# Adaptive-norm encoder step with gating unit, window pooling and feed-forward layers

A Trainium2 kernel in Tile, and a series of changes to it. Each change is traced through the code, then its result is given.

The kernel carries 1024 prompt columns and 32 sample columns, in three column tiles, through a gating unit, a pooling stage and two feed-forward layers whose norms are modulated by the conditions. Weights arrive through `stream`: `issue()` loads ahead into three `raw` tiles, and `stream_step` takes the items strictly by `state["next"]`, splitting each weight into a high and a low F32R part. The parts sit in sixteen numbered slots, ten tiles of tag `W` and six slices of one large tile of tag `R`; the sixteen early `ada` pieces use the same slots as F32 staging. TensorE forms three products per term in PSUM, and ScalarE and VectorE split operands and accumulate into `acc`. Tile sets the semaphores and hands out slots, and tag `R`, with `bufs=1`, passes from F32 staging to F32R weights, to hidden activations of `take_hid` and to the sums of `combos`.

## The inputs

The reference program's inputs, by name, type and shape:

~~~text
x_prompt: float32 [1, 1024, 1024]
x_sample: float32 [1, 32, 1024]
cache_pool: float32 [1, 1, 15, 1024]
c_prompt: float32 [1, 1024]
c_sample: float32 [1, 1024]
g_norm: float32 [2, 4, 1024]
w_ada: float32 [2, 1024, 6144]
b_ada: float32 [2, 6144]
sgu_w_in: float32 [1, 1024, 4096]
sgu_g_v: float32 [1, 2048]
sgu_w_s: float32 [1, 8, 128, 128]
sgu_b_s: float32 [1, 8, 128]
sgu_w_out: float32 [1, 2048, 1024]
pool_w_grp: float32 [1, 4, 256, 256]
pool_scale: float32 [1, 1024]
ffn_w_up: float32 [2, 1024, 4096]
ffn_w_down: float32 [2, 4096, 1024]
~~~

## The kernel

This version passes the check below. Parts that the changes do not touch are left out, as marked.

~~~python
from collections import deque
from contextlib import ExitStack
import concourse.bass as bass
import concourse.tile as tile
from concourse import mybir
from concourse.masks import make_identity
from concourse._compat import with_exitstack
F32 = mybir.dt.float32
F32R = mybir.dt.float32r
AF = mybir.ActivationFunctionType
ALU = mybir.AluOpType
AX = mybir.AxisListType
P = 128
D = 1024
KB = D // P
SEQ = 1024
DEC = 32
SGU = 2048
FF = 4096
EPS = 1e-6
HALO = 16
NV = 2
TILES = [(0, 384, 0), (384, 384, 0), (768, 256, DEC)]
NT = len(TILES)
W_SLOTS = 16
LENT = 6
RAW_SLOTS = 3
WINDOWS = (2, 4, 8, 16)
# ... lines 29 to 54 left out
):
# ... lines 56 to 59 left out
    def tick(us):
        time["pe"] += us
        time["dve"] = max(time["dve"], time["pe"] - 4.0)
    def on_dve(op, fixed, rate):
        def run(out, *args, **kw):
            n = 1
            for k in out.shape[1:]:
                n *= k
            time["dve"] += fixed + n / rate
            return op(out, *args, **kw)
        return run
# ... lines 71 to 74 left out
    def pool(name, **kw):
        return ctx.enter_context(tc.tile_pool(name=name, bufs=1, reuse_waits="tile", **kw))
    const = pool("const")
    work = pool("work")
    psum = pool("psum", space=bass.MemoryType.PSUM)
    dram = pool("dram", space=bass.MemoryType.DRAM)
# ... lines 81 to 83 left out
    ]
    hh = [None] * NT
    hl = [None] * NT
    acc = [const.tile([P, KB, HALO + n], F32, name=f"acc{t}") for t, n in enumerate(ncol)]
    xd = [dram.tile([P, KB, n], F32, name=f"xd{t}") for t, n in enumerate(ncol)]
    vd = dram.tile([SEQ + DEC, SGU], F32, name="vd")
    LAST = [(0, 0, P), (P, 0, P), (ncol[-1] - P, P - DEC, DEC)]
    xtd = dram.tile([32, 4, KB, ncol[-1]], F32, name="xtd")
    ident = const.tile([P, P], F32, name="ident")
    make_identity(nc, ident)
    onesr = const.tile([P, P], F32R, name="ones")
    ones = onesr.bitcast(F32)
    quad = const.tile([P, 32], F32, name="quad")
# ... lines 97 to 99 left out
    part = const.tile([P, 4, NV, 8], F32, name="part")
    inv = const.tile([P, 32], F32, name="inv")
    epsT = const.tile([P, 1], F32, name="eps")
# ... lines 103 to 105 left out
    def A(t, kb, c0=0, w=None):
        w = ncol[t] - c0 if w is None else w
        return acc[t][:, kb, HALO + c0 : HALO + c0 + w]
    def room(part, t, name, dtype=F32):
        return work.tile([P, KB, ncol[t]], dtype, tag=f"h{part}{t}", bufs=1, name=name)
    def ps_up(name):
        return psum.tile([P, 512], F32, tag="pu", bufs=2, name=name)
    def ps_dn(name):
        return psum.tile([P, 512], F32, tag="pd", bufs=3, name=name)
    def ps_ms(name):
        return psum.tile([P, 512], F32, tag="pm", bufs=3, name=name)
    def t_m(name):
        return work.tile([P, 384], F32, tag="m", bufs=3, name=name)
    def t_c(name):
        return work.tile([P, 384], F32, tag="c", bufs=3, name=name)
    def t_hid(kind, name, dtype=F32R):
        return work.tile([P, 384], dtype, tag="h" + kind, bufs=5, name=name)
    def t_st(name):
        return work.tile([P, 4], F32, tag="st", bufs=6, name=name)
    junk1 = t_st("junk")[:, 0:1]
    def t_x(name, shape):
        return work.tile(shape, F32, tag="x3", bufs=3, name=name)
    def t_raw(name):
        return work.tile([P, 1024], F32, tag="raw", bufs=RAW_SLOTS, name=name)
    one = t_hid("h", "one", F32)
    nc.vector.memset(one[:, :P], 1.0)
    nc.vector.tensor_copy(onesr, one[:, :P])
    rows = [
        [(g_norm.rearrange("l f (k p) -> (l f k) p", p=P), 64)],
        [(b_ada.rearrange("l (k p) -> (l k) p", p=P), 96)],
        [
            (c_prompt.rearrange("o (k p) -> (o k) p", p=P), 8),
            (c_sample.rearrange("o (k p) -> (o k) p", p=P), 8),
            (pool_scale.rearrange("o (k p) -> (o k) p", p=P), 8),
            (sgu_g_v.rearrange("o (k p) -> (o k) p", p=P), 16),
        ],
    ]
    vec_rows = [t_hid("l", f"row{i}", F32) for i in range(3)]
    vecs = [
        const.tile([P, sum(k for _, k in parts)], F32, name=f"vec{i}")
        for i, parts in enumerate(rows)
    ]
    def load_vectors(queue, i, part):
        at = sum(k for _, k in rows[i][: part.start])
        for ap, k in rows[i][part]:
            queue.dma_start(vec_rows[i][at : at + k, :P], ap)
            at += k
    csil = const.tile([P, KB, NV], F32, name="csil")
    csil32 = work.tile([P, NV, 256], F32, tag="aa", bufs=2, name="csil32").rearrange(
        "p v (k m) -> p (v k) m", m=32
    )[:, 0:KB, :]
    nc.vector.memset(csil32, 0.0)
    def bring(func):
        act(out=junk1, in_=epsT, func=func)
    def turn_conditions():
        raw = vec_rows[2]
        act(out=raw[0:16, P : 2 * P], in_=raw[0:16, :P], func=AF.Silu)
        pt = ps_ms("csilT")
        nc.tensor.transpose(pt[:, 0:16], raw[0:16, P : 2 * P], ident[0:16, 0:16])
        nc.vector.tensor_copy(csil, pt[:, 0:16].rearrange("p (v k) -> p k v", v=NV))
        nc.vector.tensor_copy(csil32[:, :, 0:NV], csil)
    def turn_vectors():
        for raw, v in zip(vec_rows, vecs):
            n = v.shape[1]
            pt = ps_ms("rowT")
            nc.tensor.transpose(pt[:, :n], raw[:n, :P], ident[:n, :n])
            nc.vector.tensor_copy(v, pt[:, :n])
    gT = vecs[0]
    bT = vecs[1]
    pscale = vecs[2][:, 16:24]
    gvT = vecs[2][:, 24:40]
    def g_of(l, f):
        return gT[:, (l * 4 + f) * 8 : (l * 4 + f) * 8 + 8]
    mod = const.tile([P, 2, 48, NV], F32, name="mod")
    sums = mod[:, 1].rearrange("p k v -> p (k v)")
    ssx = sums[:, 0:9]
    ssqv = sums[:, 16:52].rearrange("p (b q) -> p b q", q=4)
    rms = sums[:, 52:70].rearrange("p (b q) -> p b q", q=2)
    nc.vector.memset(ssx, 1.0)
    coef = const.tile([P, 2, 4, NV, 8], F32, name="coef")
    stream = []
    witem = {}
    def add_w(key, ap, shape, kind="w"):
        stream.append((kind, key, ap, shape))
    def add_ada(l, j):
        sl, q = j // 2, j % 2
        ada_last[(l, sl)] = len(stream)
        stream.append(
            (
                "ada",
                (l, sl, q),
                w_ada[l][q * 512 : (q + 1) * 512, sl * 256 : (sl + 1) * 256].rearrange(
                    "(k p) f -> p k f", p=P
                ),
                (4, 256),
            )
        )
    ada_last = {}
    slots = deque(range(LENT - W_SLOTS, LENT))
    slots.rotate(LENT + 4)
    lent = {"left": LENT, "called": False}
    held = {}
    ring = []
    def w_tile(name, key=None):
        i = slots.popleft()
        if key is None:
            slots.append(i)
        else:
            held.setdefault(key, []).append(i)
        if i < 0:
            dtype = F32 if key is None else F32R
            return work.tile([P, 1024], dtype, tag="W", bufs=W_SLOTS - LENT, name=name)
        dtype = F32 if key is None else F32R
        if ring[:1] != [dtype]:
            ring[:] = dtype, work.tile([P, LENT * 1024], dtype, tag="R", bufs=1, name=f"ring{len(ring)}")
        return ring[1][:, i * 1024 : (i + 1) * 1024]
    def w_free(key):
        for i in held.pop(key):
            if i >= 0 and lent["called"]:
                lent["left"] -= 1
            else:
                slots.append(i)
    def w_call():
        lent["called"] = True
        for i in [i for i in slots if i >= 0]:
            slots.remove(i)
            lent["left"] -= 1
    def add_wide(l, j):
        sl, q = j // 4, j % 4
        ada_last[(l, 2 * sl)] = ada_last[(l, 2 * sl + 1)] = len(stream)
        stream.append(
            (
                "wide",
                (l, sl, q),
                w_ada[l][q * 256 : (q + 1) * 256, sl * 512 : (sl + 1) * 512].rearrange(
                    "(k p) f -> p k f", p=P
                ),
                (2, 512),
            )
        )
    def add_x(b):
        if b < 8:
            ap = x_prompt[0, b * P : (b + 1) * P, :]
        else:
            ap = x_sample[0]
        stream.append(("x", b, ap, None))
    def v_item(p, q):
        return (
            ("v", p, q),
            sgu_w_in[0][q * 256 : (q + 1) * 256, SGU + p * 512 : SGU + (p + 1) * 512].rearrange(
                "(k p) f -> p k f", p=P
            ),
            (2, 512),
        )
    def w_vpiece(p):
        for q in range(4):
            add_w(*v_item(p, q))
    def w_groups(n):
        gs, _ = mixes[n]
        for g in gs:
            for k in range(2):
                f = 2 * g + k
                add_w(
                    ("u", n, g, k),
                    sgu_w_in[0][:, f * P : (f + 1) * P].rearrange("(k p) f -> p k f", p=P),
                    (8, P),
                )
        for q in range(2):
            for g in gs:
                add_w(
                    ("o", n, g, q),
                    sgu_w_out[0][g * 256 : (g + 1) * 256, q * 512 : (q + 1) * 512].rearrange(
                        "(k p) d -> p k d", p=P
                    ),
                    (2, 512),
                )
    def w_chunk(n):
        l, c, tiles, m = passes[n]
        for j in range(4 * m):
            f = 4 * c + j
            add_w(
                ("up", n, j),
                ffn_w_up[l][:, f * P : (f + 1) * P].rearrange("(k p) f -> p k f", p=P),
                (8, P),
                ("one", "two")[j % 2] if tiles == PAIR else "w",
            )
        w = 256 // m
        for q in range(4 * m):
            add_w(
                ("dn", n, q),
                ffn_w_down[l][c * 512 : (c + m) * 512, q * w : (q + 1) * w].rearrange(
                    "(j p) d -> p j d", p=P
                ),
                (4 * m, w),
            )
    every = list(range(NT))
    PAIR = every[:2]
    passes = [(0, 0, [0], 2), (0, 2, [0], 1)]
    passes += [(0, c, [1], 1) for c in range(3)]
    passes += [(0, c, PAIR, 1) for c in range(3, 8)]
    passes += [(0, c, [NT - 1], 2) for c in (0, 2, 4, 6)]
    passes += [(1, 0, [0], 2)]
    passes += [(1, c, [1], 1) for c in range(2)]
    passes += [(1, c, PAIR, 1) for c in range(2, 8)]
    passes += [(1, c, [NT - 1], 2) for c in (0, 2, 4, 6)]
    LEND_AT = ("up", 0, 0)
    rest = []
    def some_ada(n):
        for _ in range(min(n, len(rest))):
            add, l, j = rest.pop(0)
            add(l, j)
    for b in range(3):
        add_x(b)
    for q in range(4):
        for j in (8 + 2 * q, 9 + 2 * q, 2 * q, 2 * q + 1):
            add_ada(0, j)
        add_w(*v_item(0, q))
        if q == 0:
            for b in range(3, 6):
                add_x(b)
    first_ada = len(stream)
    for q in range(4):
        add_w(*v_item(1, q))
        if q < 3:
            add_x(6 + q)
    rest += [(add_ada, 0, j) for j in range(16, 40)] + [(add_wide, 0, j) for j in range(40, 48)]
    some_ada(8)
    for p in range(2, 4):
        w_vpiece(p)
        some_ada(8)
    rest += [(add_wide, 1, j) for j in (*range(8, 16), *range(8), *range(16, 48))]
    mixes = [((0, 1), every), ((2, 3), every), ((4, 5), every[:1]), ((6, 7), every[:1])]
    mixes += [((4, 5), every[1:]), ((6, 7), every[1:])]
    for n in range(len(mixes)):
        w_groups(n)
        if n < 2:
            some_ada(8)
    for n, (l, c, tiles, m) in enumerate(passes):
        w_chunk(n)
        if tiles == PAIR:
            some_ada((5, 2)[l])
        elif l == 0 and tiles != [NT - 1] and c > 0:
            some_ada(c + 1 if tiles == [1] else 2)
    some_ada(99)
    worder = [s[1] for s in stream if s[0] in ("w", "one", "two")]
    wpos = {k: i for i, k in enumerate(worder)}
    for _, key, _, _ in [s for s in stream if s[0] == "two"]:
        for x in ("A1", "A22", "S31", "S24"):
            wpos[("up", key[1], key[2] // 2, x)] = wpos[key]
    raws = {}
    loads = {}
    state = {"issued": 0, "next": 0, "raw": 0, "used": 0, "folds": 0}
    deferred = []
    def in_raw(k):
        kind, key = stream[k][:2]
        return kind != "x" and not (kind == "ada" and k < first_ada)
    x_rows = [
        room("h", t, f"x_rows{t}")
        .rearrange("p k n -> p (k n)")
        .rearrange("p (b k n) -> p b k n", k=KB, n=P if t < NT - 1 else 32)
        for t in range(NT)
    ]
    junk = room("l", NT - 1, "xsq")
    def issue():
        while state["issued"] < len(stream):
            k = state["issued"]
            kind, key, ap, shape = stream[k]
            if in_raw(k):
                if state["raw"] == RAW_SLOTS:
                    return
                state["raw"] += 1
                r = t_raw(f"raw{k}")
            elif kind == "x":
                r = x_rows[min(key // 3, NT - 1)]
                r = r[:, key % 3] if key < 6 else r
            else:
                r = w_tile(f"raw{k}")
            if kind == "x" and key < 6:
                i = nc.sync.dma_start(r, ap.rearrange("t (k n) -> t k n", n=P))
            elif kind == "x":
                for j in range(ap.shape[0] // 32):
                    for a in range(4):
                        i = nc.sync.dma_start(
                            r[32 * a : 32 * a + 32, 4 * (key - 6) + j],
                            ap[32 * j : 32 * j + 32].rearrange("s (k a m) -> s a k m", a=4, m=32)[:, a],
                        )
            else:
                i = nc.sync.dma_start(r.rearrange("p (a b) -> p a b", a=shape[0]), ap)
            raws[k] = r
            loads[key] = i.ins
            state["issued"] += 1
    def w_pair(key, w=1024):
        names = ["_".join(map(str, (x, *key))) for x in ("wh", "wl")]
        if w == 512:
            x = w_tile(names[0], key)
            witem[key] = x[:, :512], x[:, 512:]
        else:
            witem[key] = tuple(w_tile(x, key) for x in names)
        return witem[key]
    def w_split(key, r, w=1024):
        wh, wl = w_pair(key, w)
        act(out=wh, in_=r, func=AF.Copy)
        tt(out=wl, in0=r, in1=wh.bitcast(F32), op=ALU.subtract)
    def quads(n, j, r1, r2):
        a11, a12, a21, a22 = r1[:, :512], r1[:, 512:], r2[:, :512], r2[:, 512:]
        key = lambda x: ("up", n, j // 2, x)
        def first():
            w_split(key("A1"), r1)
        def second():
            tt(out=a11, in0=a11, in1=a21, op=ALU.subtract)
            tt(out=a21, in0=a21, in1=a22, op=ALU.add)
            wh, wl = w_pair(key("S31"))
            for at, x in ((512, a21), (0, a11)):
                w = slice(at, at + 512)
                act(out=wh[:, w], in_=x, func=AF.Copy)
                tt(out=wl[:, w], in0=x, in1=wh[:, w].bitcast(F32), op=ALU.subtract)
        def third():
            tt(out=a11, in0=a22, in1=a11, op=ALU.subtract)
            tt(out=a12, in0=a12, in1=a11, op=ALU.subtract)
            w_split(key("S24"), r1)
            state["raw"] -= 1
        def fourth():
            w_split(key("A22"), a22, 512)
            state["raw"] -= 1
# ... lines 430 to 448 left out
    def ada_finish(l, sl, view):
# ... lines 450 to 454 left out
        slot = {1: (0, 0), 2: (1, 1), 4: (2, 2), 5: (3, 3)}.get(which)
        if slot is not None:
            cf, gi = slot
            for v in range(NV):
# ... lines 459 to 498 left out
    def do_ada(l, sl, q, r, w):
        nq = w // 128
        if q == 0:
            aas = [
                work.tile([P, 512], F32, tag="aa", bufs=2, name=f"aa{l}_{sl}_{w}_{i}")
# ... lines 504 to 552 left out
    def defer(step, us=None):
        at = 0.0 if us is None else max(time["pe"], time["dve"]) + us
        deferred.append((at, step))
    def run_deferred(force=False):
        n = len(deferred)
        while n > 0 and (force or deferred[0][0] <= time["pe"]):
            deferred.pop(0)[1]()
            n -= 1
    def x_squares(b, r):
        act(out=junk[:, :, :P], in_=r, func=AF.Square, accum_out=ssx[:, b : b + 1])
    def x_turn(b, r):
        t = b // 3
        c0 = (b - 3 * t) * P
        for half in range(2):
# ... lines 567 to 571 left out
            src = pt.rearrange("p (a b) -> p a b", a=4)
            if half == 0 or t == 0:
                nc.vector.tensor_copy(dst, src)
            else:
                act(out=dst, in_=src, func=AF.Copy)
    x_turns = deque()
    def do_x(b, r):
        if b >= 6:
            return
        x_squares(b, r)
        if b < 3:
            x_turn(b, r)
        else:
            x_turns.append(lambda: x_turn(b, r))
    def stream_ready():
        k = state["next"]
        if k >= len(stream):
            return False
        if subs:
            return len(slots) >= subs[0][0]
        return len(slots) >= {"w": 2, "one": 2, "two": 2}.get(stream[k][0], 0)
    def stream_step():
        if not subs and stream[state["next"]][0] == "one":
            issue()
            state["next"] += 1
# ... lines 597 to 600 left out
        if kind == "two":
            if not subs:
                quads(key[1], key[2], raws.pop(k - 1), raws.pop(k))
            subs.popleft()[1]()
            if not subs:
                state["next"] += 1
            issue()
            return
        r = raws.pop(k)
        if kind == "w":
            do_w(key, r)
        elif kind == "wide":
            do_ada(*key, r, 512)
        elif kind == "ada":
            if k < first_ada:
                do_ada_pe(*key, r)
# ... lines 617 to 624 left out
    def stream_waits():
        kind, key = stream[state["next"]][:2]
        if kind in ("w", "one", "two"):
            return bool(fillers) and wpos[key] > state["used"] + 5 and time["dve"] > time["pe"] + 1.0
        return kind in ("ada", "wide") and time["dve"] > time["pe"] + 0.5
    def need_w(key):
        state["used"] = max(state["used"], wpos[key])
        while key not in witem:
            assert stream_ready(), key
            stream_step()
        return witem[key]
    def need_ada(l, which):
        k = max(ada_last[(l, which * 4 + i)] for i in range(4))
        while state["next"] <= k:
            assert stream_ready()
            stream_step()
        run_deferred(True)
    def w_finish(key):
        w_free(key)
# ... lines 644 to 646 left out
    def pull(force=False):
        def open_(f):
            return force or gates.get(f[0], 0.0) <= time["pe"]
        if sticky:
            f = sticky[-1]
            if not open_(f):
                return False
            sticky.pop()
# ... lines 655 to 660 left out
        except StopIteration:
            fillers.remove(f)
            return True
        if step is True:
            sticky.append(f)
        elif step is not False:
            gates[f[0]] = max(time["pe"], time["dve"]) + step
        return True
    def weave(streams=1):
        if streams:
            n = 0
            run_deferred()
            while n < streams and stream_ready() and not stream_waits():
                stream_step()
                n += 1
        while time["dve"] < time["pe"] and fillers:
            if not pull():
                break
    def finish(tag):
        while any(f[0] == tag for f in fillers):
            pull(True)
    def spread(t, ss, tag, out, dg):
        npr, nsm = TILES[t][1], TILES[t][2]
        blk = [(c * P, P) for c in range(npr // P)] + ([(npr, nsm)] if nsm else [])
        nb = len(blk)
        ms, r0, q = t_st(f"ms_{tag}"), t_st(f"r0_{tag}"), t_st(f"q_{tag}")
        ts(ms[:, :nb], ss[:, :nb], 1.0 / D, EPS, op0=ALU.mult, op1=ALU.add)
# ... lines 688 to 701 left out
    class Stat:
        def __init__(self, t, tag, split=True, small=False):
            self.t, self.tag, self.n, self.split, self.small = t, tag, ncol[t], split, small
        def square_small(self, k, src):
            n, w = self.n, 1 if src is None else 2
            src = A(self.t, k) if src is None else src
            if k == 0:
                self.sum = work.tile([P, 384], F32, tag="rr", bufs=2, name=f"sum_{self.tag}")[:, :n]
# ... lines 710 to 719 left out
            if k + w == KB:
                x = work.tile([P, 2, n], F32R, tag="x3", bufs=3, name=f"sx_{self.tag}")
                self.parts = [x[:, 0], x[:, 1]]
                self.split_sum(self.sum)
        def split_sum(self, sq):
            a, b = (x[:, : self.n] for x in self.parts)
            act(out=a, in_=sq, func=AF.Identity, bias=epsT)
            stt(out=b, in0=sq, scalar=epsT, in1=a.bitcast(F32), op0=ALU.add, op1=ALU.subtract)
        def square(self, k, src=None):
# ... lines 729 to 739 left out
            if w == 1:
                for j in [k - 1] if k < 7 else [6, 7] if self.split else [6]:
                    if j == 1 and not self.split:
                        stt(
                            out=sq[:, 0, :],
# ... lines 745 to 749 left out
                        )
                    elif j > 0:
                        tt(out=sq[:, 0, :], in0=sq[:, 0, :], in1=sq[:, j, :], op=ALU.add)
            else:
# ... lines 754 to 758 left out
            if k + w == KB and self.split:
                self.parts = [
                    work.tile([P, 384], F32R, tag=g, bufs=3, name=f"s{g}_{self.tag}") for g in "cm"
                ]
                self.split_sum(sq[:, 0, :])
        def finish(self, out):
# ... lines 765 to 771 left out
            r = work.tile([P, 384], F32, tag="rr", bufs=2, name=f"r_{self.tag}")[:, :n]
# ... lines 773 to 779 left out
    def residual(st, l, cf, tag, out, store=True, stat=True, loads=None, r=None, small=False):
# ... lines 781 to 783 left out
        def load(k2):
            xos[k2] = t_x(f"xo_{tag}_{k2}", [P, 2, n])
            i = nc.sync.dma_start(xos[k2], xd[t][:, 2 * k2 : 2 * k2 + 2, :])
            if loads is not None:
                loads.append(i.ins)
        if r is None:
# ... lines 790 to 817 left out
    def modulate(st, l, cf, sh, keep=False):
        t = st.t
        got = []
        yield from st.finish(got)
        yield from apply(t, l, cf, sh, got[0])
    def apply(t, l, cf, sh, r, keep=False):
        hh[t] = room("h", t, f"hh{l}_{cf}_{t}", F32R)
        hl[t] = room("l", t, f"hl{l}_{cf}_{t}", F32R)
        parts = [[(k, *seg) for seg in segs[t]] for k in range(KB)]
        if keep and len(segs[t]) == 1:
            parts = [parts[k] + parts[k + 1] for k in range(0, KB, 2)]
        for part in parts:
# ... lines 830 to 859 left out
    def first_norm(t):
        n = ncol[t]
        nb = 3
        cp = t_c(f"r_h0_{t}")
        got = []
        yield from spread(t, ssx[:, 3 * t : 3 * t + nb], f"h0_{t}", got, cp)
        act(out=cp[:, :n], in_=got[0][:, :n], func=AF.Copy)
        yield "statistics"
        yield from apply(t, 0, 0, 0, cp, keep=True)
# ... lines 869 to 880 left out
    def products(ps, n, terms, of=None):
        i0, last = (0, len(terms) - 1) if of is None else (of[0], of[1] - 1)
        tick(3 * len(terms) * (0.004 + n / 2265.0))
        for i, (wh, wl, rh, rl) in enumerate(terms, i0):
            mm(ps[:, :n], wh, rh, start=i == 0, stop=False)
            mm(ps[:, :n], wh, rl, start=False, stop=False)
            mm(ps[:, :n], wl, rh, start=False, stop=i == last)
# ... lines 888 to 921 left out
    def statistics(h):
        while next(h) != "statistics":
            pass
    def stream_to(kind, key):
        k = max(i for i, s in enumerate(stream) if s[0] == kind and s[1] == key)
        while state["next"] <= k:
            stream_step()
        run_deferred()
# ... lines 930 to 932 left out
    def early_mm(bs, q):
        wh, wl = witem[("v", 0, q)]
        for second in (False, True):
            for k, b in [(k, b) for k in range(2) for b in bs] if q == 0 else [
                (k, b) for b in bs for k in range(2)
            ]:
# ... lines 939 to 943 left out
                for a in (a_h,) if second else (a_h, a_l):
                    mm(
                        early_ps[b],
                        a,
                        (wl if second else wh)[:, w],
                        start=kb == 0 and a is a_h and not second,
                        stop=kb == KB - 1 and second,
                    )
    def early_end(bs):
        for b in bs:
            v_end(early_ps[b], 0, b)
    def conditions(q):
        stream_to("ada", (0, 4 + q, 1))
        stream_to("ada", (0, q, 1))
    def fold():
        pe_folds.pop(0)()
    def turn():
        x_turns.popleft()()
    def lo():
        late_lo.popleft()()
    def row(h):
        next(h)
        next(h)
# ... lines 967 to 1040 left out
    rv = const.tile([P, 9], F32, name="rv")
    def v_rms(t):
        c = slice(3 * t, 3 * t + 3)
        x, m, q = rv[:, c], rms[:, c, 0], rms[:, c, 1]
        nc.vector.tensor_reduce(out=x, in_=ssqv[:, c, :], op=ALU.add, axis=AX.X)
        ts(m, x, 1.0 / SGU, EPS, op0=ALU.mult, op1=ALU.add)
        act(out=x, in_=m, func=AF.Sqrt)
        nc.vector.reciprocal(out=x, in_=x)
        tt(out=q, in0=x, in1=x, op=ALU.mult)
        stt(out=q, in0=q, scalar=-0.5, in1=m, op0=ALU.mult, op1=ALU.mult)
        stt(out=x, in0=q, scalar=1.5, in1=x, op0=ALU.add, op1=ALU.mult)
    hs = []
    def last_normed():
# ... lines 1054 to 1062 left out
        for half in range(2):
            x = work.tile([P, 384], F32R, tag="rr", bufs=2, name=f"hs{half}")[:, : 8 * DEC].rearrange(
                "p (k n) -> p k n", k=4
            )
            ks = slice(4 * half, 4 * half + 4)
            nc.vector.tensor_copy(x[:, :, 0:DEC], hh[NT - 1][:, ks, 256 : 256 + DEC])
            nc.vector.tensor_copy(x[:, :, DEC:], hl[NT - 1][:, ks, 256 : 256 + DEC])
            hs.append(x)
    h2_steps = last_normed()
# ... lines 1072 to 1074 left out
    for p, b in v_order:
# ... lines 1076 to 1078 left out
        next(h2_steps, None)
        if p == 2 and b < NT:
            with tc.issue_after(loads[("v", 2, 3)]):
                nc.sync.dma_start(xd[b], acc[b][:, :, HALO:])
# ... lines 1083 to 1106 left out
    def flush():
        while pending:
            pending.pop(0)()
    def split(dst_hi, dst_lo, src, n):
        act(out=dst_hi[:, :n], in_=src[:, :n], func=AF.Copy)
        tt(out=dst_lo[:, :n], in0=src[:, :n], in1=dst_hi[:, :n].bitcast(F32), op=ALU.subtract)
    def accumulate(t, d, ps, first):
        n = ncol[t]
        if first:
            act(out=A(t, d), in_=ps[:, :n], func=AF.Copy)
        else:
            tt(out=A(t, d), in0=A(t, d), in1=ps[:, :n], op=ALU.add)
    def up_terms(wkey, t):
        wh, wl = need_w(wkey)
        return [
            (wh[:, k * P : (k + 1) * P], wl[:, k * P : (k + 1) * P], hh[t][:, k, :], hl[t][:, k, :])
            for k in range(KB)
        ]
    sgu_stack = ExitStack()
    sgu = sgu_stack.enter_context(tc.tile_pool(name="sgu", bufs=1, reuse_waits="tile"))
    def sgu_group(g):
        wt = sgu.tile([P, P], F32, tag="wt", bufs=2, name=f"wt{g}")
        with tc.issue_after(loads[("v", 2, 3)]):
            nc.sync.dma_start(wt, sgu_w_s[0, g])
        bb = sgu.tile([P, P], F32, tag="bs", bufs=2, name=f"bs{g}")
        with tc.issue_after(loads[("v", 2, 3)]):
            nc.sync.dma_start(bb, sgu_b_s[0, g].partition_broadcast(P))
        def turn():
            pt = ps_ms(f"wsT{g}")
            nc.tensor.transpose(pt[:, :P], wt, ident)
            nc.vector.tensor_copy(wt, pt[:, :P])
            nc.vector.memset(wt[64:P, 0:64], 0.0)
        return wt, bb, [turn]
    def sgu_item(p, t, mix, after):
        gs, tiles = mixes[p]
        last = t == tiles[-1]
        n = ncol[t]
        col0, npr, nsm = TILES[t]
# ... lines 1145 to 1158 left out
        def factors(g):
            wt, _, turn = mix[g]
            while turn:
                turn.pop()()
            wr = wrs[g] = t_m(f"wr{g}_{t}")
            for c in range(nch):
                b = col0 // P + c
                ts(wr[:, c * P : (c + 1) * P], wt, rv[:, b : b + 1], None, op0=ALU.mult)
            if nsm:
                ts(wr[:, npr : npr + nsm], wt[:, :nsm], rv[:, 8:9], None, op0=ALU.mult)
# ... lines 1169 to 1228 left out
        def down():
            for d in range(KB):
# ... lines 1231 to 1237 left out
                accumulate(t, d, ps, gs[0] == 0)
                if d == 0 and after is not None:
                    st = Stat(t, f"rs_{t}")
                if after is not None:
                    st.square(d)
                if last and d % 4 == 3:
                    for g in gs:
                        w_finish(("o", p, g, d // 4))
                weave(d % 2)
            if after is not None:
                after(st)
        for j in range(4):
# ... lines 1250 to 1258 left out
    def take_hid(name, many):
        if not many:
            more_hid[:] = [None, 0]
        else:
            i = more_hid[1]
            more_hid[1] += 1
            if i % 10 >= 5:
                if more_hid[0] is None:
                    assert not lent["left"]
                    more_hid[0] = work.tile([P, 5, 2, 384], F32R, tag="R", bufs=1, name="fx" + name)
                return more_hid[0][:, i % 5, 0], more_hid[0][:, i % 5, 1]
        return t_hid("h", "fh" + name), t_hid("l", "fl" + name)
    def ffn_item(p, t, after):
        l, c, tiles, m = passes[p]
        last = t == tiles[-1]
        n = ncol[t]
        hid = []
# ... lines 1276 to 1286 left out
        def down():
            for d in range(KB):
# ... lines 1289 to 1296 left out
                accumulate(t, d, ps, c == 0)
                if d == 0 and after is not None:
                    st = Stat(t, f"rf{l}_{t}", l == 0 or t < NT - 1)
                if after is not None:
                    st.square(d)
                    if l == 1 and t == NT - 1:
                        scale_last(d)
                        if d < len(LAST):
                            turn_x(d)
                        if d in (2, 4, 6):
# ... lines 1307 to 1310 left out
                weave((d + 1) * m % 2 == 0)
            if after is not None:
                after(st)
        for j in range(4 * m):
            up(j)
            weave()
            if j == 0:
                flush()
                if tiles == [1] and c == 0:
                    singles.append(l)
                    if l == 1:
                        fillers.appendleft(("combos", combos()))
                if l == 1 and c + m == 8 and last and t == NT - 1:
                    load_last()
        if m > 1:
# ... lines 1326 to 1328 left out
    def pair_item(p, after, ends):
        l, c, tiles, _ = passes[p]
        n = ncol[0]
        hid = {t: [None] * 4 for t in tiles}
        made = [0]
        def keep(t, j, r, src=None):
# ... lines 1335 to 1339 left out
            if made[0] < 5:
                a, b = t_hid("h", "fh" + name), t_hid("l", "fl" + name)
            elif made[0] < 7:
                a, b = spare_hid[made[0] - 5]
            else:
                x = work.tile([P, 768], F32R, tag="x3", bufs=3, name="fx" + name)
# ... lines 1346 to 1349 left out
        def parts(x):
            if x > 0:
                return combo[x]
            t, k0 = {-11: (1, 0), -21: (1, HK), -22: (0, HK)}[x]
            return [(hh[t][:, k0 + k, :], hl[t][:, k0 + k, :]) for k in range(HK)]
        def quad_product(ps, jp, w, x, first):
            key, at = w
            wh, wl = need_w(("up", p, jp, key))
            tick(12 * (0.004 + n / 2265.0))
            for k, (rh, rl) in enumerate(parts(x)):
                o = slice(at + k * P, at + (k + 1) * P)
                mm(ps[:, :n], wh[:, o], rh, start=first and k == 0, stop=False, skip_group_check=True)
                mm(ps[:, :n], wh[:, o], rl, start=False, stop=False, skip_group_check=True)
                mm(ps[:, :n], wl[:, o], rh, start=False, stop=k == HK - 1, skip_group_check=True)
        def copy(ps, name):
            x = t_c(name)
            act(out=x, in_=ps[:, :n], func=AF.Copy)
            return x
        def add(a, b, name):
            r = t_m(name)
            tt(out=r, in0=a[:, :n], in1=b[:, :n], op=ALU.add)
            return r
# ... lines 1372 to 1374 left out
            def done(key):
                w_finish(("up", p, jp, key))
# ... lines 1377 to 1407 left out
        def term(wh, wl, t, j, d):
            o = j * 256 + (d % 2) * P
            a, b = hid[t][j]
            return wh[:, o : o + P], wl[:, o : o + P], a[:, :n], b[:, :n]
        def down():
            sts = {}
            for q in range(4):
                wh, wl = need_w(("dn", p, q))
                for t in tiles:
                    two = [(d, ps_dn(f"pg{l}_{c}_{t}_{d}")) for d in (2 * q, 2 * q + 1)]
                    wait = 3 if q == 0 and t == tiles[-1] else 4
                    for part in (range(wait), range(wait, 4)):
                        for d, ps in two if wait < 4 else ():
                            products(ps, n, [term(wh, wl, t, j, d) for j in part], (part[0], 4))
                    for d, ps in two:
# ... lines 1423 to 1425 left out
                        if t in ends:
                            if d == 0:
                                sts[t] = Stat(t, f"rf{l}_{t}")
                            sts[t].square(d)
                        if d % 2 == 1 and t == tiles[-1]:
                            w_finish(("dn", p, q))
                        weave(d % 2)
# ... lines 1433 to 1435 left out
        up(1)
        if passes[p + 1][2] != PAIR:
            finish(f"ffn{l}_{NT - 1}")
            fillers.append(late_norm.pop())
        down()
    last_ps = {}
    def rows_last(part, name):
        x = room(part, 0, name).rearrange("p k n -> p (k n)")
        return x.rearrange("p (b d) -> p b d", d=D)
    def load_last():
        last_ps["raw"] = rows_last("l", "xraw")
        for i, (c0, r0, nr) in enumerate(LAST):
            for r in range(r0, r0 + nr, 32):
                nc.sync.dma_start(
                    last_ps["raw"][r : r + 32, i].rearrange("p (j m) -> p j m", m=32),
                    xtd[:, :, :, c0 + r : c0 + r + 32].rearrange("s a k m -> s (a k) m"),
                )
    def turn_x(i):
        if i == 0:
            last_ps["x"] = rows_last("h", "xlast")
        _, r0, nr = LAST[i]
        turn32(
            last_ps["x"][r0 : r0 + nr, i].rearrange("p (k a s) -> p a k s", k=KB, a=4),
            last_ps["raw"][r0 : r0 + nr, i].rearrange("p (a k m) -> p a k m", a=4, k=KB),
        )
    def scale_last(d):
        t = NT - 1
        for c0, w, v in segs[t]:
            a = A(t, d, c0, w)
            act(out=a, in_=a, func=AF.Copy, scale=coef[:, 1, 3, v, d : d + 1])
    def turn_last(d):
        half = d // 4
        for i, (c0, _, _) in enumerate(LAST):
            if d % 4 == 0:
                take = ps_up if half == 0 and i < 2 else (ps_ms if half == 0 or i < 2 else ps_dn)
                last_ps[(i, half)] = take(f"yT{i}_{half}")
            nc.tensor.transpose(
                last_ps[(i, half)][:, (d % 4) * P : (d % 4 + 1) * P], A(NT - 1, d, c0, P), ident
            )
    def mix_to_ffn(st, l):
        t = st.t
        out = []
        need_ada(l, 2)
        last = t == NT - 1
        yield from residual(st, l, 1, f"r1_{l}_{t}", out, store=l == 0 or not last, small=l == 1 and last)
        if l == 1 and last:
            for a in range(4):
# ... lines 1483 to 1496 left out
    HK = KB // 2
    def both(t, k):
        return hh[t][:, k : k + 2, :].bitcast(F32), hl[t][:, k : k + 2, :].bitcast(F32)
    def t_two(name):
        return t_x(name, [P, 768]).rearrange("p (k n) -> p k n", k=2)
    def keep_parts(x, out):
        for i, (h, l) in enumerate(out):
            act(out=h, in_=x[:, i, :], func=AF.Copy)
            tt(out=l, in0=x[:, i, :], in1=h.bitcast(F32), op=ALU.subtract)
    def combos():
        while lent["left"] or not singles:
            yield 1.0
        singles.clear()
        units = []
        for tag, n in (("R", 8), ("hh2", 3), ("hl2", 3)):
            x = work.tile([P, n, 2, 384], F32R, tag=tag, bufs=1, name=f"combo_{tag}")
# ... lines 1513 to 1537 left out
    def to_ffn0(st):
        fillers.append((f"ffn0_{st.t}", mix_to_ffn(st, 0)))
    for p, (gs, tiles) in enumerate(mixes):
        mix = {g: sgu_group(g) for g in gs}
        for t in tiles:
            sgu_item(p, t, mix, to_ffn0 if gs[-1] == 7 else None)
    sgu_stack.close()
    late = pool("late")
    pool_ext = {}
    def to_pool(st):
# ... lines 1548 to 1550 left out
        def run():
            need_ada(0, 5)
            out = []
            r = []
            small = t == NT - 1
            if small:
                yield from st.finish(r)
                while len(combined) < 2:
                    yield 1.0
            yield from residual(st, 0, 3, f"r2_0_{t}", out, r=r[0] if r else None, small=small)
# ... lines 1561 to 1602 left out
            if t == 0:
                nc.vector.memset(acc[0][:, :, 0:HALO], 0.0)
            if t + 1 < NT:
                nc.vector.tensor_copy(acc[t + 1][:, :, 0:HALO], acc[t][:, :, n : n + HALO])
            yield 0.5 if t == NT - 1 else False
            if t == NT - 1:
                for src, out_ap, nm in (
                    (acc[t][:, :, HALO + npr - 32 : HALO + npr], state_pool_prompt[0, 0], "p"),
# ... lines 1611 to 1669 left out
            for g in range(4):
# ... lines 1671 to 1674 left out
                else:
                    wg = late.tile([P, 2, 256], F32, tag="wg", bufs=1, name=f"wg{t}_{g}")
# ... lines 1677 to 1689 left out
    def run_ffn(l, after):
        for p, (pl, c, tiles, m) in enumerate(passes):
            if pl != l:
                continue
            ends = [t for t in tiles if not any(q[0] == l and t in q[2] for q in passes[p + 1 :])]
            if tiles == PAIR:
                pair_item(p, after, ends)
                continue
            for t in tiles:
                if c == 0:
                    if any(f[0] == f"ffn{l}_{t}" for f in fillers):
# ... lines 1701 to 1705 left out
    def turn_out(t):
        y_sq[t] = room("hl"[t], 1, f"y_sq{t}").rearrange("p k n -> p (k n)")
        for i in range(TILES[t][1] // 32):
            turn32(
                y_sq[t][:, 256 * i : 256 * i + 256].rearrange("p (k s) -> p k s", k=KB),
                acc[t][:, :, HALO + 32 * i : HALO + 32 * i + 32],
            )
            yield i % 2 == 0
    def store_out(t, queue, ks):
        col0, npr, _ = TILES[t]
        y = y_prompt[0, col0 : col0 + npr, :].rearrange("(i m) c -> m i c", m=32)
        for k in ks:
            for a in range(4):
                x = y_sq[t][32 * a : 32 * a + 32].rearrange("p (i k s) -> p i k s", k=KB, s=32)
                c = k * P + 32 * a
                queue.dma_start(y[:, :, c : c + 32], x[:, :, k])
            yield 5.0
    def to_out(st):
# ... lines 1724 to 1730 left out
        def last():
            turn_last(KB - 2)
            pn = ps_dn("pn_last")
            nb = len(LAST)
            for k in (0, KB - 1):
                if k > 0:
# ... lines 1737 to 1782 left out
        def run():
            need_ada(1, 5)
            if t == NT - 1:
                yield from last()
                return
# ... lines 1788 to 1799 left out
    flush()
    for t in range(NT):
        finish(f"out_{t}")
_INS = [
# ... lines 1804 to 1807 left out
_OUTS = [
# ... lines 1809 to 1814 left out
def kernel(**inputs):
# ... lines 1816 to 1824 left out
    for name in _INS:
        a = _np.ascontiguousarray(inputs[name])
        arrays[f"in_{name}_dram"] = a
        args.append(
            nc.dram_tensor(
                f"in_{name}_dram", a.shape, _mybir.dt.from_np(a.dtype), kind="ExternalInput"
            ).ap()
        )
    for i, (shape, dtype) in enumerate(_OUTS):
        dt = _mybir.dt.from_np(_np.dtype(dtype))
        args.append(nc.dram_tensor(f"out_{i}_dram", shape, dt, kind="ExternalOutput").ap())
    with _tile.TileContext(nc) as tc:
        tile_stream_encoder_step(tc, *args)
    r = _run(nc, [arrays], core_ids=[0])
    return tuple(r.results[0][f"out_{i}_dram"] for i in range(len(_OUTS)))
~~~

## The check

Each version is built for the chip and then run in the instruction-level simulator with its race detector on. The run must end, and the outputs must be finite and agree with the reference within bounds. A version can fail by a data race (a PSUM bank conflict among them), a semaphore race, a deadlock, NaN or inf, wrong values, a read of memory that it has not written, or a refusal by the build. The simulator fills memory that was never written with NaN and refuses most reads of bytes that still belong to an earlier tile. Tile gives a tile its slot at its first write; tiles of one tag take their slots in the order in which the code first writes them, while other ready work may be reordered; a deadlock over slots is found when the kernel is built.

## Change 1, to the kernel above

~~~diff
--- before.py
+++ after.py
@@ -202,7 +202,7 @@
         )
     ada_last = {}
     slots = deque(range(LENT - W_SLOTS, LENT))
-    slots.rotate(LENT + 4)
+    slots.rotate(LENT)
     lent = {"left": LENT, "called": False}
     held = {}
     ring = []
~~~

The change rotates `slots` by `LENT` rather than `LENT + 4`, so `w_tile` hands out the six `ring` slots before any `W` slot. Two things are to be checked: whether all reads of the F32 `ring` tile can finish without waiting on work behind the first write of its F32R successor, and whether `lent["left"]` reaches zero before `combos` or `take_hid` needs tag `R`.

`deque(range(LENT - W_SLOTS, LENT))` holds -10 to 5, and `rotate(LENT)` puts 0 to 5 in front. The stream has `ada` pieces at 3-6, weight `("v", 0, 0)` at 7, and `ada` pieces at 11-14. The first `issue()` runs to item 25, because weights 7, 15 and 20 fill `RAW_SLOTS`. Pieces 3, 4, 5, 6, 11 and 12 thus fill `ring0`, F32, and after sixteen unkeyed draws slot 0 leads again.

Item 7's pair then draws slots 0 and 1 as F32R, and `ring[:1] != [dtype]` creates `ring2` in tag `R`, `bufs=1`. Its first write needs the slot; `ring0` keeps it until pieces 11 and 12 are read; `stream_step` reaches those only behind item 7. `early_mm`, which opens `early_ps[b]` with that `wh`, stands still, and so do the first writes of later PSUM tiles of its tag. Item 7's raw tile stays unread, so item 25's load gets no slot.

`lent["left"]` counts each of six slots out once under any rotation, but the build deadlocks on tag `R` first.

Verdict: it deadlocks.

Result: the version deadlocked.

~~~text
DeadlockException: Deadlock detected!
Tile ring2_288 (needed by I-289, InstActivation from kernel.py::437) is waiting for a slot of tag 'R' of pool 'work' (bufs=1); all of that tag's slots are held by ring0_133.
Tile raw25_290 (needed by I-291, InstDMACopy from kernel.py::393) is waiting for a slot of tag 'raw' of pool 'work' (bufs=3); all of that tag's slots are held by raw15_149, raw20_159, raw7_138.
If the tiles on a line above must be live at the same time, raise bufs= for their tag or give some of them another tag.
  line 1836, in kernel: with _tile.TileContext(nc) as tc:
~~~

## Change 2, to the kernel above

~~~diff
--- before.py
+++ after.py
@@ -202,7 +202,7 @@
         )
     ada_last = {}
     slots = deque(range(LENT - W_SLOTS, LENT))
-    slots.rotate(LENT + 4)
+    slots.rotate(LENT)
     lent = {"left": LENT, "called": False}
     held = {}
     ring = []
@@ -217,7 +217,7 @@
             return work.tile([P, 1024], dtype, tag="W", bufs=W_SLOTS - LENT, name=name)
         dtype = F32 if key is None else F32R
         if ring[:1] != [dtype]:
-            ring[:] = dtype, work.tile([P, LENT * 1024], dtype, tag="R", bufs=1, name=f"ring{len(ring)}")
+            ring[:2] = dtype, work.tile([P, LENT * 1024], dtype, tag="R", bufs=1, name=f"ring_{i}")
         return ring[1][:, i * 1024 : (i + 1) * 1024]
     def w_free(key):
         for i in held.pop(key):
~~~

The change rotates `slots` by `LENT`, so `ring` slots go out first, and `w_tile` replaces `ring[:2]` and names the tile after slot `i`. Two things are to be checked: whether the names `ring_{i}` keep successive `R` tiles distinct wherever that is required, and whether the F32 `ring` tile's last reads can run without waiting on work behind the F32R tile's first write.

`ring_{i}` takes its number from the slot that triggers the switch. After `rotate(LENT)` the deque starts at 0, so the F32 tile, begun by `ada` piece 3, is `ring_0`. Sixteen unkeyed draws bring slot 0 back to the front, so the F32R tile is `ring_0` as well. Slots are shared by `tag="R"`, and `ps_ms("rowT")` already gives one name to three tiles, so the repeated name is harmless; `ring[:2]` still leaves dtype and tile.

The first `issue()` stops at item 25, with weights 7, 15 and 20 in the three raw slots. Slots 0 to 5 then hold pieces 3, 4, 5, 6, 11 and 12. `stream_step` meets weight 7 before 11 and 12, and its pair draws slots 0 and 1 as F32R.

That first write wants the single `R` slot. The F32 tile frees it only after pieces 11 and 12 are read, and those reads stand behind the write, as does `early_mm` on its `wh`. Item 7's raw tile is never consumed, so item 25 cannot load: a deadlock over slots.

Verdict: it deadlocks.

Result: the version deadlocked.

~~~text
DeadlockException: Deadlock detected!
Tile ring_0_288 (needed by I-289, InstActivation from kernel.py::437) is waiting for a slot of tag 'R' of pool 'work' (bufs=1); all of that tag's slots are held by ring_0_133.
Tile raw25_290 (needed by I-291, InstDMACopy from kernel.py::393) is waiting for a slot of tag 'raw' of pool 'work' (bufs=3); all of that tag's slots are held by raw15_149, raw20_159, raw7_138.
If the tiles on a line above must be live at the same time, raise bufs= for their tag or give some of them another tag.
  line 1836, in kernel: with _tile.TileContext(nc) as tc:
~~~

## Change 3, to the kernel above

~~~diff
--- before.py
+++ after.py
@@ -300,13 +300,14 @@
             )
     every = list(range(NT))
     PAIR = every[:2]
-    passes = [(0, 0, [0], 2), (0, 2, [0], 1)]
-    passes += [(0, c, [1], 1) for c in range(3)]
-    passes += [(0, c, PAIR, 1) for c in range(3, 8)]
+    passes = [(0, c, [0], 2) for c in (0, 2)]
+    passes += [(0, c, [1], 1) for c in (0, 1)]
+    passes += [(0, c, PAIR, 1) for c in range(4, 8)]
+    passes += [(0, 2, [1], 2)]
     passes += [(0, c, [NT - 1], 2) for c in (0, 2, 4, 6)]
-    passes += [(1, 0, [0], 2)]
-    passes += [(1, c, [1], 1) for c in range(2)]
-    passes += [(1, c, PAIR, 1) for c in range(2, 8)]
+    passes += [(1, c, [0], 2) for c in (0, 2)]
+    passes += [(1, c, [1], 1) for c in range(4)]
+    passes += [(1, c, PAIR, 1) for c in range(4, 8)]
     passes += [(1, c, [NT - 1], 2) for c in (0, 2, 4, 6)]
     LEND_AT = ("up", 0, 0)
     rest = []
@@ -343,9 +344,9 @@
     for n, (l, c, tiles, m) in enumerate(passes):
         w_chunk(n)
         if tiles == PAIR:
-            some_ada((5, 2)[l])
-        elif l == 0 and tiles != [NT - 1] and c > 0:
-            some_ada(c + 1 if tiles == [1] else 2)
+            some_ada((6, 2)[l])
+        elif l == 0 and tiles == [0]:
+            some_ada(4)
     some_ada(99)
     worder = [s[1] for s in stream if s[0] in ("w", "one", "two")]
     wpos = {k: i for i, k in enumerate(worder)}
~~~

The change regroups `passes`, running tile 1's chunks 2 and 3 of layer 0 after the `PAIR` passes, and respaces the `some_ada` calls. Two things are to be checked: whether `hh[1]`, `hl[1]` and `acc[1]` stay valid until that later pass, with `after` run once per tile, and whether the `R` tiles of `take_hid` and `combos` succeed one another without a circular wait.

Tile 1 of layer 0 runs chunks 0 and 1 alone, 4-7 in `PAIR`, then 2-3 with `m` 2; tile 0 runs 0-3 and 4-7. `accumulate` overwrites only for `c == 0`, still tile 1's first pass, so the late pass adds. `combos` writes tags `R`, `hh2`, `hl2` and `x3` and part of `hh[0]` and `hl[0]`, leaving `hh[1]` and `hl[1]` alone. Tile 0's pooling writes `acc[1][:, :, 0:HALO]`, while `A` starts at column `HALO`. `ends` is `[0]` in the last `PAIR` pass, because tile 1 recurs, and `[1]` in the late pass: one `after` each.

In tag `R`, tile 0's passes, with `m` 2, run `down()` before tile 1's `c == 0` pass calls `singles.append(l)`, and `combos` yields while `not singles`; its tile therefore follows the hidden tile's reads in code. The last `PAIR` pass sees `passes[p + 1][2] != PAIR`, and its `up(1)` precedes its `down()` and the late pass, so `take_hid`'s next tile follows the combination reads. No tile waits on reads behind its own first write.

The respaced `some_ada` calls place 4 + 4 + 4·6 = 32 pieces in layer 0, against 2 + 2 + 3 + 5·5 = 32.

Verdict: it passes the check.

Result: the version passed the check.

## Change 4, to the kernel above

~~~diff
--- before.py
+++ after.py
@@ -202,22 +202,28 @@
         )
     ada_last = {}
     slots = deque(range(LENT - W_SLOTS, LENT))
-    slots.rotate(LENT + 4)
+    slots.rotate(LENT)
     lent = {"left": LENT, "called": False}
     held = {}
     ring = []
     def w_tile(name, key=None):
-        i = slots.popleft()
+        early = len(ring) < 3
         if key is None:
+            i = next(i for i in slots if (i >= 0) == early)
+            slots.remove(i)
             slots.append(i)
+            if i == LENT - 1:
+                ring.append(True)
         else:
+            i = next(i for i in slots if i < 0 or not early)
+            slots.remove(i)
             held.setdefault(key, []).append(i)
         if i < 0:
             dtype = F32 if key is None else F32R
             return work.tile([P, 1024], dtype, tag="W", bufs=W_SLOTS - LENT, name=name)
         dtype = F32 if key is None else F32R
         if ring[:1] != [dtype]:
-            ring[:] = dtype, work.tile([P, LENT * 1024], dtype, tag="R", bufs=1, name=f"ring{len(ring)}")
+            ring[:2] = dtype, work.tile([P, LENT * 1024], dtype, tag="R", bufs=1, name=f"ring_{i}")
         return ring[1][:, i * 1024 : (i + 1) * 1024]
     def w_free(key):
         for i in held.pop(key):
~~~

The change rotates `slots` by `LENT` and makes `w_tile` choose slots by sign, keeping keyed weights out of the `ring` slots until slot `LENT - 1` is handed out. Two things are to be checked: whether the F32 `ring` tile's reads can all finish without waiting on work behind its F32R successor's first write, and whether the appended `True` switches `early` at the intended slot.

`early` is `len(ring) < 3`, and unkeyed draws under it take slots 0 to 5 in turn: `ada` pieces 3, 4, 5, 6, 11 and 12 of the stream. All six are drawn inside the first `issue()`, which returns only at item 25, where weights 7, 15 and 20 have filled `RAW_SLOTS`. Pieces 13 to 24 take -10 to -1, and the deque again starts at 0. No split has run yet, since `stream_step` needs `raws` filled.

Weight 7 is the first keyed draw. `early` is already false, so `i < 0 or not early` admits slot 0, and an F32R tile is made in tag `R`, `bufs=1`. Its first write needs the F32 tile's slot; that is freed by reads of pieces 11 and 12; these follow item 7 in `state["next"]` order, as `early_mm` on its `wh` does. Item 7's raw tile stays held, and item 25 cannot load.

The `True` is appended at slot `LENT - 1` as written, but it marks piece 12 being issued, not read. The guard covers no keyed draw, and the slots deadlock.

Verdict: it deadlocks.

Result: the version deadlocked.

~~~text
DeadlockException: Deadlock detected!
Tile ring_0_288 (needed by I-289, InstActivation from kernel.py::443) is waiting for a slot of tag 'R' of pool 'work' (bufs=1); all of that tag's slots are held by ring_0_133.
Tile raw25_290 (needed by I-291, InstDMACopy from kernel.py::399) is waiting for a slot of tag 'raw' of pool 'work' (bufs=3); all of that tag's slots are held by raw15_149, raw20_159, raw7_138.
If the tiles on a line above must be live at the same time, raise bufs= for their tag or give some of them another tag.
  line 1842, in kernel: with _tile.TileContext(nc) as tc:
~~~
